# A change to a kernel

A Trainium2 kernel in raw Bass. Each change is traced through the code before it is run; then its result is given, and at the end why.

## The inputs

From the reference program:

~~~python
D_MODEL = 2048
BATCH = 1
SEQ = 256
DEPTH = 1
DEC_BATCH = 8
DEC_SEQ = 1
PAST_LEN = 1024
PAGE_SIZE = 128
EPS = 1e-6
NEG_INF = -1e30
F32 = jnp.float32
POOL_WINDOWS = (2, 4, 8, 16)
POOL_GROUP = D_MODEL // 8
POOL_WIDTH = POOL_GROUP * len(POOL_WINDOWS)
POOL_HIST = max(POOL_WINDOWS) - 1
DIL_CONFIGS = ((128, 1), (512, 4), (2048, 16))
N_DIL = len(DIL_CONFIGS)
DIL_HEAD_DIM = 128
DIL_HEADS = D_MODEL // 256
DIL_WIDTH = DIL_HEADS * DIL_HEAD_DIM
DIL_BLOCK = 128
GLA_HEADS = 4
GLA_KEY_WIDTH = D_MODEL // 2
GLA_VAL_WIDTH = D_MODEL
GLA_DK = GLA_KEY_WIDTH // GLA_HEADS
GLA_DV = GLA_VAL_WIDTH // GLA_HEADS
GLA_RANK = 16
GLA_TAU = 16.0
GLA_CHUNK = 64
N_BRANCH = 3
COL_SIZES = (POOL_WIDTH,) + (DIL_WIDTH,) * (3 * N_DIL) + (GLA_KEY_WIDTH, GLA_KEY_WIDTH, GLA_VAL_WIDTH, GLA_VAL_WIDTH, GLA_RANK, N_BRANCH * D_MODEL)
N_IN = sum(COL_SIZES)
REL_BUCKETS = 32
REL_MAX_DIST = 2048
N_REL_HEADS = N_DIL * DIL_HEADS
MEM_LEN = 256
X_HEADS = 4
D_FF = 11 * D_MODEL // 4
~~~

The reference program's inputs, by name, type and shape:

~~~text
x_prompt: float32 [1, 256, 2048]
x_sample: float32 [8, 1, 2048]
state_pool: float32 [1, 8, 15, 1024]
cache_dil1_kv: float32 [1, 8, 128, 2, 8, 128]
cache_dil2_kv: float32 [1, 8, 512, 2, 8, 128]
cache_dil3_kv: float32 [1, 8, 1024, 2, 8, 128]
state_gla: float32 [1, 8, 4, 256, 512]
cache_mem_kv: float32 [1, 8, 256, 2, 4, 256]
state_ffn_conv: float32 [1, 8, 2, 11264]
mem_prompt: float32 [1, 256, 2048]
rel_bias: float32 [32, 24]
norm_mix_pre: float32 [1, 2048]
norm_mix_post: float32 [1, 2048]
w_in: float32 [1, 2048, 22544]
pool_w: float32 [1, 4, 256, 256]
pool_scale: float32 [1, 1024]
gla_w_a2: float32 [1, 16, 1024]
gla_b_a: float32 [1, 1024]
gla_norm: float32 [1, 2048]
w_br_pool: float32 [1, 1024, 2048]
w_br_dil: float32 [1, 1024, 2048]
w_br_gla: float32 [1, 2048, 2048]
w_mix_out: float32 [1, 2048, 2048]
norm_x_pre: float32 [1, 2048]
norm_x_post: float32 [1, 2048]
norm_mem: float32 [1, 2048]
w_xq: float32 [1, 2048, 1024]
w_xkv: float32 [1, 2048, 2048]
w_xo: float32 [1, 1024, 2048]
norm_ffn_pre: float32 [1, 2048]
norm_ffn_post: float32 [1, 2048]
w_up: float32 [1, 2048, 11264]
conv_w: float32 [1, 3, 11264]
conv_b: float32 [1, 11264]
w_down: float32 [1, 5632, 2048]
~~~

## The kernel

This version passes the check below. Parts that the changes do not touch are left out, as marked.

~~~python
from contextlib import ExitStack
import numpy as np
import concourse.bass as bass
from concourse import mybir
from concourse.alu_op_type import AluOpType as ALU
F32 = mybir.dt.float32
F32R = mybir.dt.float32r
ACT = mybir.ActivationFunctionType
AX = mybir.AxisListType
ds = bass.ds
P = 128
D = 2048
NP = 256
NS = 8
T = NP + NS
KB = D // P
SLOT = KB * P
RING = 3
# ... lines 19 to 28 left out
DILS = (1, 4, 16)
DSLOTS = (128, 128, 64)
CACHE = (128, 512, 1024)
SSEEN = sum(DSLOTS)
H = 8
E = 128
# ... lines 35 to 43 left out
        self.sem, self.names = sem, names.split()
# ... lines 45 to 51 left out
    def at(self, name, body=0):
        return self.sem, body * self.n + (self.n + self.names.index(name) + 1)
class Phase:
    def __init__(self, book, slots, outs, bodies):
        self.c0, self.slots, self.outs = book["c"], slots, outs
# ... lines 57 to 70 left out
    def saved(self, k, i=0):
        b = self.outs[k]
        return self.evac[b], i * self.outs.count(b) + (self.base[b] + self.outs[:k].count(b) + 2)
    def before(self, b, i=0):
        return self.evac[b], i * self.outs.count(b) + (self.base[b] + 1)
def build(nc, A):
    with ExitStack() as ctx:
        def sem(name):
            return ctx.enter_context(nc.semaphore(name))
# ... lines 80 to 85 left out
        def at(name, shape, off, dt=F32):
            return nc.alloc_sbuf_tensor_at(name, shape, dtype=dt, offset=off, align_bytes=8)
# ... lines 88 to 90 left out
        R_YH, R_YL = (region(FH * TB) for _ in range(2))
# ... lines 92 to 94 left out
        R_Z = region(21984)
# ... lines 96 to 148 left out
        kcache = at("k_cache", [P, NS, E], yt3)
# ... lines 150 to 175 left out
        hm_hi = at("memory_normed_hi", [P, KB, NP], R_YH, F32R)
        hm_lo = at("memory_normed_lo", [P, KB, NP], R_YL, F32R)
# ... lines 178 to 181 left out
        acc = at("squares_sum", [P, T], R_Z + 16384)
# ... lines 183 to 204 left out
        cg = at("ffn_gate", [P, 3, T], R_Z + 9152)
# ... lines 206 to 220 left out
        projected = sem("slots_projected")
# ... lines 222 to 226 left out
        PH_GLA_B = Phase(book, 6, [1, 2, 0, 1, 2, 0], 4)
# ... lines 228 to 237 left out
        THREE = [0, 1, 2]
        PH_MO = Phase(book, 3, THREE, 5)
        PH_MO_E = Phase(book, 1, [0], 1)
        PH_KV = Phase(book, 3, [1, 2, 0], 5)
# ... lines 242 to 246 left out
        for half in range(2):
# ... lines 248 to 251 left out
        def steps(name, names):
            counted.append(Steps(sem(name), names))
            return counted[-1]
# ... lines 255 to 265 left out
        V_GLA = steps("vector_gla", "qs0 qs1 kh0 ks0 kh1 ks1 khtok vtok0 vtok1 S0_0 S0_1 S1_0 S1_1 S2_0 S2_1 S3_0 S3_1")
        P_GLA = steps("tensor_gla", "t_kh a t_v0 t_v1 t_vs o0a u0 o1a i1 u1 i2 u2 i3 u3")
        G_GLA = steps("gpsimd_gla", "mask")
        A_GT = steps("scalar_gla_tail", " ".join(f"sd{b}_{t}" for b in range(NS) for t in range(2))
                     + " os sq root yh0 yh1 yh2 yh3")
        V_GT = steps("vector_gla_tail", " ".join(f"sn{b}_{t}" for b in range(NS) for t in range(2))
# ... lines 272 to 282 stand in the diff
        V_DE = steps("vector_dil_branch_end", "add0 add1 add2 add3")
        A_PO = steps("scalar_pool", "h0 d0 h1 d1 h2 d2 h3 d3 " + " ".join(f"y{t}" for t in range(8)))
        V_PO = steps("vector_pool", "pos cinv " + " ".join(
            (f"l{g - 1} ua{g - 1} ub{g - 1} " if g else "") + " ".join(f"w{g}_{k}" for k in range(g + 1))
            + f" f{g} dp{g} ds{g}" for g in range(4)) + " l3 ua3 ub3")
        P_PO = steps("tensor_pool", "h0 h1 o0 h2 o1 h3 o2 " + " ".join(f"w{t}" for t in range(7)) + " o3")
# ... lines 289 to 300 left out
        V_OUT = {"mix": steps("vector_mix_out", "acc0 acc1 acc2"), "mix_end": steps("vector_mix_out_end", "acc0"),
                 "xo": steps("vector_xo", " ".join(f"acc{k}" for k in range(6))),
                 "xo_end": steps("vector_xo_end", "acc0 acc1 acc2 acc3"),
                 "down": steps("vector_down", "acc0 acc1 acc2"), "down_end": steps("vector_down_end", "acc0")}
        A_OUT = {"down": steps("scalar_down", "sq0 sq1 sq2"), "down_end": steps("scalar_down_end", "sq0")}
# ... lines 306 to 318 left out
        P_KV = steps("tensor_mem_kv", "t0 t1 t2")
# ... lines 320 to 328 left out
        V_X = steps("vector_x", x_names(["mx mxs rc n0 n1", "k0 k1 k2 k3", "ol k4 k5 k6 k7", "smx smxs src sn", "", "ols"]))
# ... lines 330 to 332 left out
        P_H = steps("tensor_conv_history", "h0 h1 h2 h3")
# ... lines 334 to 344 stand in the diff
        V_Y = steps("vector_y", "c0 c1 c2 c3 c4 " + " ".join(f"y{c} z{c}" for c in range(4)))
# ... lines 346 to 348 left out
        bt_in = sem("bias_table_loaded")
        dq_st = sem("dil_q_stored")
        bs_in = sem("bias_sample_loaded")
        k_in = sem("k_cache_loaded")
        v_in = sem("v_cache_loaded")
        qb_in = sem("q_spread_loaded")
        kv_st = [sem(f"kv{g}_stored") for g in range(3)]
        qs_st = [sem(f"qkv_sample{g}_stored") for g in range(3)]
# ... lines 357 to 370 left out
        def split_hi(act, p, j, i=0, ahead=RING):
            r = p.s(j + ahead)
            act.wait_ge(projected, p.c(j, i) + 1)
            act.wait_ge(slot_loaded[r], (p.third(j, i) + 2) * 16)
            nc.scalar.activation(w_hi[:, r, :], raw[:, r, :], ACT.Copy).then_inc(hi_ready, 1)
        def split_lo(dve, p, j, i=0, ahead=RING):
            r = p.s(j + ahead)
            dve.wait_ge(hi_ready, p.c(j, i) + RING + 1)
            dve.wait_ge(projected, p.c(j, i) + 1)
            nc.vector.tensor_tensor(w_lo[:, r, :], raw[:, r, :], w_hi[:, r, :].bitcast(F32),
                                    ALU.subtract).then_inc(lo_ready, 1)
# ... lines 382 to 387 left out
        def product(pe, p, j, k, i, blocks, last=True, first=True, fresh=True, cols=T):
            if fresh:
                pe.wait_ge(lo_ready, p.c(j, i) + RING + 1)
            r, out = p.s(j), bank[p.outs[k]][:, 0:cols]
            if first:
                pe.wait_ge(*p.freed(k, i))
            for n, (off, xh, xl) in enumerate(blocks):
                wh, wl = w_hi[:, r, off:off + P], w_lo[:, r, off:off + P]
                nc.tensor.matmul(out, wh, xh, start=first and n == 0, stop=False)
                nc.tensor.matmul(out, wh, xl, start=False, stop=False)
                mm = nc.tensor.matmul(out, wl, xh, start=False, stop=last and n == len(blocks) - 1)
            return mm
        def more(p, j, i):
            return not isinstance(i, int) or p.c(j, i) + RING < SLOTS
        def over(x_hi, x_lo, n=KB, off=0, b0=0, width=P):
            return [(off + k * width, x_hi[:, b0 + k, :], x_lo[:, b0 + k, :]) for k in range(n)]
# ... lines 404 to 410 left out
        def wait_loop(pool, *waits):
            for s, value in waits:
                pool.wait_ge(s, value)
            pool.sem_inc(gpsimd_turns, 1)
        def wait_here(sp, *waits):
            for s, value in waits:
                sp.wait_ge(s, value)
            sp.sem_inc(sp_turns, 1)
# ... lines 419 to 421 left out
        def _(sp):
# ... lines 423 to 426 left out
            with sp.Fori(0, 4) as h:
                for j in range(12):
                    kind, t = [("q", 0), ("q", 1), ("k", 0), ("k", 1)][j] if j < 4 else ("vr"[j // 8], j % 4)
# ... lines 430 to 442 left out
            for j, src in enumerate([bg_src(12), gate_src(2, 15), bg_src(13), bg_src(14), bg_src(15)]):
                load(sp, PH_GLA_E, j, 0, src)
# ... lines 445 to 447 left out
            def cache_rows(g, kv, h):
# ... lines 449 to 455 stand in the diff
                wait_here(sp, P_DT.at("pvs", h - 1))
                for g in range(3):
                    src, n = cache_rows(g, 1, h)
                    sp.dma_start(vcache[0:n, g, :, :], src).then_inc(v_in, 16)
            def bias_load(h):
                wait_here(sp, V_DIL.at("b0_2", h - 1))
                sp.dma_start(btab[:, :, :], d_btab[:, ds(h, 1)].rearrange("g a q k -> q (g a) k")).then_inc(bt_in, 16)
            def dil_loads(h, first):
                for j in range(9):
                    if not first:
                        if j == 2:
# ... lines 467 to 473 stand in the diff
                            sp.wait_ge(bt_made, 48)
# ... lines 475 to 477 left out
                    if j == 8:
                        k_load(h, 0)
# ... lines 480 to 493 left out
            def dil_last(j):
                if j == 1:
                    k_load(7, 1)
                if j == 2:
                    v_load(7)
                if j == 3:
                    k_load(7, 2)
            pair_branch_loads(PH_DIL_G, PH_DIL_B, PH_DIL_E, 1, A["w_br_dil"][0], dil_last)
            sp.wait_ge(*G_DT.at("st2", 7))
            sp.wait_ge(*P_DT.at("pvs", 7))
            sp.dma_start(ptok[:, :], A["state_pool"][0].rearrange("b r c -> (b r) c")).then_inc(ph_in, 16)
# ... lines 505 to 556 left out
        def _(pool):
# ... lines 558 to 597 left out
            def gla_tail(h):
                for b in range(4):
                    ss_load(h, b)
                for b in range(8):
                    wait_loop(pool, V_GT.at(f"sn{b}_1", h))
# ... lines 603 to 614 left out
            def dil_group(h, g, step):
# ... lines 616 to 622 stand in the diff
                wait_loop(pool, (A_DT if g == 2 else A_DIL).at(f"kv{g}", h))
# ... lines 624 to 637 left out
            def dil_tail(h):
                dil_group(h, 2, G_DT("st2"))
                wait_loop(pool, V_DT.at("sbn", h - 1))
# ... lines 641 to 643 left out
            with pool.Fori(1, 8) as h:
                dil_tail(h - 1)
                dil_body(h)
            dil_tail(7)
            pool.wait_ge(*P_DT.at("pvs", 7))
            nc.gpsimd.memset(u_ctx[:, :, 0:UP], 0.0)
            nc.gpsimd.memset(u_ctx[:, :, US - 1:US], 0.0).then_inc(G_PO("zero"), 1)
            pool.dma_start(A["pool_s"][0][:, 0:14, :], A["state_pool"][0][:, 1:15, :]).then_inc(po_out, 16)
# ... lines 652 to 658 left out
            def k_half(h, half):
                for b in range(4 * half, 4 * half + 4):
                    pool.dma_start(kc2[:, b, :, :], mem_cache[0, h, :, b]).then_inc(kc_in[half], 16)
# ... lines 662 to 681 left out
            for c in range(4):
                pool.wait_ge(*V_Y.at(f"z{c}"))
                pool.wait_ge(*A_Y.at(f"y{c}"))
                cols = slice(c * 512, c * 512 + 512)
# ... lines 686 to 690 left out
        def _(act):
# ... lines 692 to 694 left out
            for name, r0 in groups:
                src = A[name].rearrange("l (t p) -> (l t) p", p=P)
# ... lines 697 to 842 left out
            for j in range(5):
                act.wait_ge(projected, p.c(j) + 1)
                if j == 1:
                    act.wait_ge(*p.saved(0))
# ... lines 847 to 850 left out
            def dil_body(h, tail, first=False):
                p = PH_DIL
                for j in range(9):
                    g = j // 3
                    act.wait_ge(projected, p.c(j, h) + 1)
                    if first and j == 0:
                        act.wait_ge(*PH_GLA_E.saved(4))
                    act.wait_ge(*(P_DT if g == 2 else P_DIL).at(f"qs{g}", h - 1))
# ... lines 859 to 866 stand in the diff
                        copy(kvtok[:, g, :, :, :].rearrange("p v m e -> p (v m e)"), bank[6][:, :])\
                            .then_inc(A_DIL(f"kv{g}"), 1)
                    if j == 8:
                        for n, (sc, st, mx) in enumerate(((s1, 0, "mx1"), (s0, 1, "mx0"))):
                            act.wait_ge(*V_DIL.at(mx, h))
                            flat = sc[:, :, :].rearrange("p g k -> p (g k)")
                            nc.scalar.activation(flat, flat, ACT.Exp, bias=dst[:, st:st + 1],
                                                 accum_out=dst[:, 2 + st:3 + st]).then_inc(A_DIL(("e1", "e0")[n]), 1)
            def dil_tail(k, h):
# ... lines 876 to 883 left out
                        copy(pT[:, g, :], bank[3 + g][:, 0:384]).then_inc(A_DT(f"pt{g}"), 1)
# ... lines 885 to 899 stand in the diff
            with act.Fori(1, 8) as h:
                dil_body(h, lambda k: dil_tail(k, h - 1))
            def pair_gates(p_g, p_b, p_e, ring, tail):
                for j in range(4):
                    act.wait_ge(projected, p_g.c(j) + 1)
                    nc.scalar.activation(ring[:, j, :], bank[p_g.outs[j]][:, 0:T], ACT.Sigmoid)\
# ... lines 906 to 912 stand in the diff
                        act.wait_ge(projected, p_b.c(j, i) + 1)
                        if j % 3:
                            q, r = j // 3, j % 3 - 1
                            k = 4 * q + 2 + r
                            act.wait_ge(*p_b.saved(4 * q + r, i))
# ... lines 918 to 1015 left out
            def kv_tile(p, j, i, before):
                act.wait_ge(projected, p.c(j, i) + 1)
                act.wait_ge(*before)
                copy(kvr[:, j, :], bank[p.outs[j]][:, 0:NP]).then_inc(evac[p.outs[j]], 1)
                split_hi(act, p, j, i)
# ... lines 1021 to 1080 left out
            for j in range(2):
                for r in range(2):
                    xo_tile(PH_XO_E, "xo_end", j, r, 0)
                split_hi(act, PH_XO_E, j)
            norm(1, PC_FPRE)
            for half, (up, up_e, down, down_e) in enumerate(PH_FFN):
# ... lines 1087 to 1092 stand in the diff
                    else:
                        before = V_F[half].at("lo0", 6)
                    act.wait_ge(*before)
                    c = (cg, cv)[kind][:, q, :]
# ... lines 1097 to 1109 stand in the diff
                for j in range(2):
                    conv(up_e, A_FE[half], V_FE[half], j, 0, 21)
                def down_tile(p, S, k, i, n):
                    for r in range(2):
                        act.wait_ge(projected, p.c(2 * k + r, i) + 1)
                        if r and half == 0:
# ... lines 1116 to 1118 left out
                        if r and half == 1:
                            act.wait_ge(*p.saved(k, i))
                            act.wait_ge(*(V_OUT["down"].at(f"acc{k}", i - 1) if S == "down" else V_OUT["down"].at("acc0", 4)))
                            nc.scalar.activation(sqr[:, k:k + 1, :], merged[:, ds(n, 1), :], ACT.Square)\
                                .then_inc(A_OUT[S](f"sq{k}"), 1)
                with act.Fori(0, 4) as i:
                    for k in range(3):
                        down_tile(down, "down", k, i, i * 3 + k)
                for k in range(3):
                    down_tile(down, "down", k, 4, 12 + k)
# ... lines 1129 to 1134 left out
        def _(pe):
# ... lines 1136 to 1287 left out
            def dil_turn(h, g, st):
                pe.wait_ge(*PH_DIL.saved(3 * g + 2, h))
                pe.wait_ge(*(A_DT.at("kv2", h - 1) if g == 0 else A_DIL.at(f"kv{g - 1}", h)))
                for v in range(2):
                    for m in range(2):
                        mm = turn(bank[6][:, (2 * v + m) * P:(2 * v + m + 1) * P],
                                  qkvT[:, 3 * g + 1 + v, m * P:m * P + P], P)
                mm.then_inc(st(f"kv{g}"), 1)
                pe.wait_ge(*(V_DT.at("yl", h - 1) if g == 0 else V_DT.at("yls", h - 1) if g == 1 else V_DIL.at("qk1", h)))
                for v in range(3):
                    mm = turn(bank[7][0:NS, v * P:v * P + P], qkvT[:, 3 * g + v, NP:T], P)
                mm.then_inc(st(f"qs{g}"), 1)
            def dil_body(h, tail):
                for j in range(9):
                    product(pe, PH_DIL, j, j, h, H_BLOCKS).then_inc(projected, 1)
                    if j == 4:
                        pe.wait_ge(*V_DIL.at("qk0", h))
# ... lines 1305 to 1312 stand in the diff
                if k == 1:
                    pe.wait_ge(*V_DIL.at("n0", h))
                    for g in range(3):
                        for n, src in enumerate((s0[:, g, :], s1[:, g, 0:P], s1[:, g, P:NP])):
                            mm = turn(bank[3 + g][:, n * P:n * P + P], src, P)
                        mm.then_inc(P_DT(f"pt{g}"), 1)
                if k == 2:
                    pe.wait_ge(*A_DT.at("kv2", h))
                    pe.wait_ge(*V_DT.at("qk2", h))
                    pe.wait_ge(*A_DT.at("pt2", h))
                    pe.wait_ge(*V_DT.at("pt1", h))
                    for g in range(3):
                        nc.tensor.matmul(bank[7][:, 0:NP], kvtok[:, g, 1, 0, :], pT[:, g, 0:NP], start=g == 0, stop=False,
                                         skip_group_check=True)
# ... lines 1327 to 1346 stand in the diff
                    for g in range(3):
                        nc.tensor.matmul(bank[7][:, 32:40], vnew[:, g, :], pdiag[:, g, :], start=g == 0, stop=False,
                                         skip_group_check=True)
                    for g in range(3):
                        n = DSLOTS[g]
# ... lines 1352 to 1358 left out
            def pair_products(p_g, p_b, p_e, x_hi, x_lo, tail, ready):
# ... lines 1360 to 1366 stand in the diff
                def pair(p, j, k, i):
                    for r in range(2):
                        mm = product(pe, p, j, k + r, i, over(x_hi, x_lo, 8, r * P, 0, 2 * P), fresh=r == 0)
                    mm.then_inc(projected, 1)
                with pe.Fori(0, 3) as i:
                    for q in range(2):
                        pair(p_b, 3 * q, 4 * q, i)
                        for r in range(2):
                            product(pe, p_b, 3 * q + 1 + r, 4 * q + 2 + r, i, H_BLOCKS).then_inc(projected, 1)
# ... lines 1376 to 1412 left out
            with pe.Fori(0, 3) as i:
                for j in range(3):
                    product(pe, PH_MO, j, j, i, MERGED_BLOCKS).then_inc(projected, 1)
# ... lines 1416 to 1420 left out
            with pe.Fori(3, 5) as i:
                for j in range(3):
                    product(pe, PH_MO, j, j, i, MERGED_BLOCKS).then_inc(projected, 1)
            product(pe, PH_MO_E, 0, 0, 0, MERGED_BLOCKS).then_inc(projected, 1)
            def norm(n, last_acc):
# ... lines 1426 to 1431 stand in the diff
                        out = bank[3 + t % 3]
# ... lines 1433 to 1443 left out
            def kv_tile(p, Pt, j, i):
                product(pe, p, j, j, i, MEM_BLOCKS, cols=NP).then_inc(projected, 1)
            def kv_turn(p, Pt, j, i, before):
                pe.wait_ge(*p.saved(j, i))
                pe.wait_ge(*before)
                for m in range(2):
                    mm = turn(bank[6][:, m * P:m * P + P], kvr[:, j, m * P:m * P + P], P)
# ... lines 1451 to 1457 stand in the diff
                        kv_turn(PH_KV, P_KV, 2, i - 1, V_KV.at("t1", i - 1))
# ... lines 1459 to 1461 left out
            kv_tile(PH_KV_E, P_KE, 0, 0)
            kv_turn(PH_KV, P_KV, 2, 4, V_KV.at("t1", 4))
# ... lines 1464 to 1469 left out
            def x_piece(p, h):
                if p == 0:
                    for t in range(2):
                        pe.wait_ge(*PH_XQ.saved(2 * h + t))
# ... lines 1474 to 1554 left out
            for half, (up, up_e, down, down_e) in enumerate(PH_FFN):
                with pe.Fori(0, 7) as i:
                    for j in range(6):
                        product(pe, up, j, j, i, H_BLOCKS).then_inc(projected, 1)
                for j in range(2):
                    product(pe, up_e, j, j, 0, H_BLOCKS).then_inc(projected, 1)
# ... lines 1561 to 1568 stand in the diff
                if half == 1:
                    for c in range(5):
# ... lines 1571 to 1593 left out
        def _(dve):
# ... lines 1595 to 1600 left out
            nc.vector.tensor_copy(sbias_all[:, 0:SSEEN + 3], bank[6][0:8, 0:SSEEN + 3]).then_inc(V_SET("sb"), 1)
# ... lines 1602 to 1732 left out
            for j in range(5):
                if j != 1:
                    n = (0, None, 1, 2, 0)[j]
                    saved = [PH_GLA_B.saved(1, 3), None, PH_GLA_B.saved(3, 3), PH_GLA_B.saved(5, 3), p.saved(1)][j]
# ... lines 1737 to 1741 left out
            def dil_bias(h, g):
                dve.wait_ge(*P_DIL.at(f"s_{g}", h))
# ... lines 1744 to 1746 left out
                nc.vector.scalar_tensor_tensor(out=s1[:, g, :], in0=late, scalar=SC, in1=btab[:, g, :],
                                               op0=ALU.mult, op1=ALU.add).then_inc(V_DIL(f"b1_{g}"), 1)
                nc.vector.scalar_tensor_tensor(out=s0[:, g, :], in0=bank[5][:, g * P:g * P + P], scalar=SC,
                                               in1=btab[:, g, P:NP], op0=ALU.mult, op1=ALU.add)\
                    .then_inc(V_DIL(f"b0_{g}"), 1)
            def dil_qk(h, g, st, saved):
                dve.wait_ge(*(P_DT if g == 2 else P_DIL).at(f"qs{g}", h))
                dve.wait_ge(*saved)
                nc.vector.tensor_copy(qkvs[:, g, :], bank[7][0:NS, 0:384]).then_inc(st(f"qk{g}"), 1)
            def dil_cached(h, g, st):
                n = DSLOTS[g]
                dve.wait_ge(qb_in, h * 48 + (16 * g + 16))
                dve.wait_ge(k_in, h * 48 + (16 * g + 16))
                nc.vector.tensor_tensor(kcache[0:n, :, :], kcache[0:n, :, :], qspread[0:n, :, :], ALU.mult)\
                    .then_inc(st(f"m{g}"), 1)
                dve.wait_ge(*st.at(f"m{g}", h))
                nc.vector.tensor_reduce(sct[0:n, g, :], kcache[0:n, :, :], AX.X, ALU.add).then_inc(st(f"sc{g}"), 1)
            def dil_body(h, tail):
                p = PH_DIL
                for j in range(9):
                    split_lo(dve, p, j, h)
# ... lines 1768 to 1775 stand in the diff
                        dil_cached(h, 0, V_DIL)
                    if j == 8:
                        dve.wait_ge(*V_DIL.at("b0_2", h))
                        for n, sc in enumerate((s1, s0)):
                            nc.vector.tensor_reduce(dst[:, n:n + 1], sc[:, :, :].rearrange("p g k -> p (g k)"), AX.X,
                                                    ALU.max, negate=True).then_inc(V_DIL(("mx1", "mx0")[n]), 1)
                        dve.wait_ge(*A_DIL.at("e0", h))
                        nc.vector.reciprocal(dst[:, 4:6], dst[:, 2:4]).then_inc(V_DIL("rc"), 1)
                        dve.wait_ge(*V_DIL.at("rc", h))
# ... lines 1785 to 1803 stand in the diff
                            dve.wait_ge(*V_DT.at(f"nw{g - 1}", h))
                        nc.vector.tensor_tensor_reduce(out=qk_junk[:, :], in0=qkvs[:, g, 0:E], in1=qkvs[:, g, E:2 * E],
                                                       scale=1.0, scalar=0.0, op0=ALU.mult, op1=ALU.add,
# ... lines 1807 to 1813 stand in the diff
                    dve.wait_ge(*P_DT.at("pst", h - 1))
                    nc.vector.scalar_tensor_tensor(out=ssamp[:, 0:SSEEN], in0=bank[7][0:NS, 0:SSEEN], scalar=SC,
                                                   in1=bsamp[:, 0:SSEEN], op0=ALU.mult, op1=ALU.add)\
                        .then_inc(V_DT("sb"), 1)
                    nc.vector.scalar_tensor_tensor(out=ssamp[:, SSEEN:SSEEN + 3], in0=snew[:, 0:3], scalar=SC,
                                                   in1=bsamp[:, SSEEN:SSEEN + 3], op0=ALU.mult, op1=ALU.add)\
                        .then_inc(V_DT("sbn"), 1)
                    dve.wait_ge(*V_DT.at("sbn", h))
                    nc.vector.tensor_reduce(dss[:, 0:1], ssamp[:, 0:SSEEN + 3], AX.X, ALU.max, negate=True)\
                        .then_inc(V_DT("smx"), 1)
                    dve.wait_ge(*A_DT.at("se", h))
                    nc.vector.reciprocal(dss[:, 2:3], dss[:, 1:2]).then_inc(V_DT("src"), 1)
                    dve.wait_ge(*V_DT.at("src", h))
                    nc.vector.tensor_scalar(ssamp[:, 0:SSEEN + 3], ssamp[:, 0:SSEEN + 3], dss[:, 2:3], None, ALU.mult)\
                        .then_inc(V_DT("sn"), 1)
                    dve.wait_ge(*V_DT.at("sn", h))
# ... lines 1830 to 1836 stand in the diff
                                            y_hi[:, row, NP:T].bitcast(F32), ALU.subtract).then_inc(V_DT("yls"), 1)
            dil_body(0, lambda k: None)
            with dve.Fori(1, 8) as h:
                dil_body(h, lambda k: dil_tail(k, h - 1))
            def pair_sums(p_g, p_b, p_e, ring, tmp, tail, B, E_):
# ... lines 1842 to 1848 stand in the diff
                    for r in range(2):
                        dve.wait_ge(*gate_wait(g0 + r))
                        if S is E_ and s0 == 0:
                            dve.wait_ge(*B.at(f"add{r + 2}", 2))
                        else:
                            dve.wait_ge(*S.at(f"add{(s0 + r + 2) % 4}", i if s0 else i - 1))
                        nc.vector.tensor_tensor(tmp[:, r, :], ring[:, g0 + r, :], bank[p.outs[k + r]][:, 0:T], ALU.mult)\
                            .then_inc(evac[p.outs[k + r]], 1)
                        dve.wait_ge(*p.saved(k + r, i))
                        m = merged[:, ds(n + r, 1), :]
                        nc.vector.tensor_tensor(m, m, tmp[:, r:r + 1, :], ALU.add).then_inc(S(f"add{s0 + r}"), 1)
# ... lines 1860 to 1885 left out
            for j in range(8):
# ... lines 1887 to 1894 left out
                src = u
                dve.wait_ge(*A_PO.at(f"h{g}"))
                for k in range(g + 1):
# ... lines 1898 to 1902 left out
                    src = wsum[k % 2]
# ... lines 1904 to 1927 left out
            nc.vector.memset(acc[:, :], 0.0).then_inc(V_MH("zero"), 1)
            dve.wait_ge(*V_MH.at("zero"))
            def add_squares(p, S, j, k, i, before):
                dve.wait_ge(*p.saved(k, i))
                dve.wait_ge(*before)
# ... lines 1933 to 1940 stand in the diff
                            .then_inc(V_MM("var"), 1)
# ... lines 1942 to 1946 left out
            for t in range(KB):
                dve.wait_ge(*A_MM.at(f"hi{t}"))
                nc.vector.scalar_tensor_tensor(out=hm_lo[:, t, :], in0=bank[3 + t % 4][:, 0:NP], scalar=param(PC_MEM, t),
                                               in1=hm_hi[:, t, :].bitcast(F32), op0=ALU.mult, op1=ALU.subtract)\
# ... lines 1951 to 1958 stand in the diff
                    dve.wait_ge(*wait)
# ... lines 1960 to 1993 left out
            def kv_tile(p, j, i, key=None):
                split_lo(dve, p, j, i)
                if key:
                    dve.wait_ge(*p.saved(j, i))
                    nc.vector.tensor_copy(key[0][:, key[1]:key[1] + 1, :], kvr[:, j:j + 1, :]).then_inc(V_KK(f"k{j}"), 1)
# ... lines 1999 to 2066 left out
            for s, pieces in enumerate(X_ORDER):
                if s < 8:
                    split_lo(dve, PH_XQ, s)
# ... lines 2070 to 2076 stand in the diff
                        before = V_OUT["xo"].at(f"acc{(k + 5) % 6}", i if k else i - 1)
# ... lines 2078 to 2083 stand in the diff
            for j in range(2):
                xo_slot(PH_XO_E, "xo_end", j, 0)
# ... lines 2086 to 2090 left out
            dve.wait_ge(*V_H.at("h3"))
            for half, (up, up_e, down, down_e) in enumerate(PH_FFN):
# ... lines 2093 to 2099 stand in the diff
                    def tap(k, out, src):
                        return nc.vector.scalar_tensor_tensor(out=out, in0=src, scalar=param(PC_CW + 88 * k + col, n),
# ... lines 2102 to 2107 left out
                    if kind:
                        dve.wait_ge(*S.at(f"g{q}", i))
                        dve.wait_ge(*p.saved(j, i))
                        v = cv[:, q:q + 1, :]
                        nc.vector.tensor_tensor(v, cg[:, q:q + 1, :], v, ALU.mult).then_inc(V(f"m{q}"), 1)
# ... lines 2113 to 2118 stand in the diff
                for j in range(2):
                    conv(up_e, A_FE[half], V_FE[half], j, 0, 21)
                def down_tile(p, S, k, i, n):
                    for r in range(2):
                        if more(p, 2 * k + r, i):
                            split_lo(dve, p, 2 * k + r, i)
                        elif r:
                            dve.wait_ge(projected, p.c(2 * k + r, i) + 1)
                        if r and half == 1:
# ... lines 2128 to 2130 left out
                            dve.wait_ge(*A_OUT[S].at(f"sq{k}", i))
                            if S == "down":
                                dve.wait_ge(*V_OUT[S].at(f"acc{(k + 2) % 3}", i if k else i - 1))
                            else:
                                dve.wait_ge(*V_OUT["down"].at("acc2", 4))
# ... lines 2136 to 2139 left out
                        down_tile(down, "down", k, i, i * 3 + k)
                for k in range(3):
                    down_tile(down, "down", k, 4, 12 + k)
# ... lines 2143 to 2182 left out
def kernel(**inputs):
# ... lines 2184 to 2186 left out
    arrays, A = {}, {}
    for name in _INS + ["onehot"]:
        a = np.ascontiguousarray(inputs[name]) if name != "onehot" else bias_onehot()
        arrays[f"in_{name}"] = a
        A[name] = nc.dram_tensor(f"in_{name}", a.shape, mybir.dt.from_np(a.dtype), kind="ExternalInput").ap()
    for name, shape in _OUTS:
        A[name] = nc.dram_tensor(f"out_{name}", shape, F32, kind="ExternalOutput").ap()
# ... lines 2194 to 2196 left out
~~~

## The check

Each version is built for the chip and then run in the instruction-level simulator with its race detector on. The run must end, and the outputs must be finite and agree with the reference within bounds. A version can fail by a data race, a semaphore race, a deadlock, NaN or inf, wrong values, a read of memory that it has not written, or a refusal by the build. The simulator fills memory that was never written with NaN and refuses most reads of bytes that still belong to an earlier tile.

## Change 1, to the kernel above

~~~diff
--- before.py
+++ after.py
@@ -272,11 +272,11 @@
                      + " var rstd on osr yl0 yl1 yl2 yl3")
         P_GT = steps("tensor_gla_tail", " ".join(f"os{b}" for b in range(NS)) + " ssq")
         A_DIL = steps("scalar_dil", "kv0 kv1 e1 e0")
-        V_DIL = steps("vector_dil", "b1_0 b0_0 qk0 b1_1 b0_1 m0 sc0 qk1 b1_2 b0_2 mx1 mx0 rc n1 n0 m1 sc1")
-        P_DIL = steps("tensor_dil", "s_0 kv0 qs0 s_1 kv1 qs1 s_2")
+        V_DIL = steps("vector_dil", "b1_0 b0_0 qk0 b1_1 b0_1 m0 sc0 b1_2 b0_2 qk1 mx1 mx0 rc n1 n0")
+        P_DIL = steps("tensor_dil", "s_0 kv0 qs0 s_1 s_2 kv1 qs1")
         G_DIL = steps("gpsimd_dil", "st0 st1")
         A_DT = steps("scalar_dil_tail", "kv2 pt0 pt2 yh se ps0 ps1 yhs")
-        V_DT = steps("vector_dil_tail", "qk2 pt1 yl m2 sc2 nw0 nw1 nw2 vn sb sbn smx src sn dg0 dg1 dg2 yls")
+        V_DT = steps("vector_dil_tail", "qk2 pt1 m1 sc1 yl nw0 nw1 nw2 vn m2 sc2 sb sbn smx src sn dg0 dg1 dg2 yls")
         P_DT = steps("tensor_dil_tail", "kv2 qs2 pt0 pt1 pt2 pv sct pst pvs")
         G_DT = steps("gpsimd_dil_tail", "st2")
         V_DB = steps("vector_dil_branch", "add0 add1 add2 add3")
@@ -334,11 +334,11 @@
         V_H = steps("vector_conv_history", "h0 h1 h2 h3")
         A_F, V_F, A_FE, V_FE = [], [], [], []
         for half in range(2):
-            A_F.append(steps(f"scalar_ffn{half}", " ".join(f"c{2 * q} c{2 * q + 1} n{2 * q + 1} g{q} hi{q}" for q in range(3))
-                             .replace("c0 c1", "c0 n0 c1").replace("c2 c3", "c2 n2 c3").replace("c4 c5", "c4 n4 c5")))
+            A_F.append(steps(f"scalar_ffn{half}", " ".join(f"c{2 * q} n{2 * q} g{q} c{2 * q + 1} n{2 * q + 1} hi{q}"
+                                                        for q in range(3))))
             V_F.append(steps(f"vector_ffn{half}", " ".join(
                 f"s{2 * q} r{2 * q} w{2 * q} s{2 * q + 1} r{2 * q + 1} w{2 * q + 1} m{q} lo{q}" for q in range(3))))
-            A_FE.append(steps(f"scalar_ffn{half}_end", "c0 n0 c1 n1 g0 hi0"))
+            A_FE.append(steps(f"scalar_ffn{half}_end", "c0 n0 g0 c1 n1 hi0"))
             V_FE.append(steps(f"vector_ffn{half}_end", "s0 r0 w0 s1 r1 w1 m0 lo0"))
         P_Y = steps("tensor_y", "c0 c1 c2 c3 c4 " + " ".join(f"y{c}" for c in range(4)))
         A_Y = steps("scalar_y", " ".join(f"y{c}" for c in range(4)))
@@ -449,7 +449,7 @@
                 n = DSLOTS[g]
                 return caches[g][:, 0:CACHE[g]:DILS[g], kv, ds(h, 1), :].rearrange("b s a e -> s b (a e)"), n
             def k_load(h, g):
-                wait_here(sp, V_DT.at("sc2", h - 1) if g == 0 else V_DIL.at(f"sc{g - 1}", h))
+                wait_here(sp, V_DT.at("sc2", h - 1) if g == 0 else V_DIL.at("sc0", h) if g == 1 else V_DT.at("sc1", h))
                 src, n = cache_rows(g, 0, h)
                 sp.dma_start(kcache[0:n, :, :], src).then_inc(k_in, 16)
             def v_load(h):
@@ -467,7 +467,7 @@
                             k_load(h - 1, 1)
                         if j == 3:
                             v_load(h - 1)
-                        if j == 4:
+                        if j == 5:
                             k_load(h - 1, 2)
                     if j == 5:
                         if first:
@@ -616,7 +616,8 @@
                 new = A[f"dil{g + 1}_s"][0]
                 wait_loop(pool, (V_DT if g == 2 else V_DIL).at(f"qk{g}", h))
                 pool.dma_start(d_q[ds(h, 1), g].rearrange("a b e -> (a b) e"), qkvs[:, g, 0:E]).then_inc(dq_st, 16)
-                wait_loop(pool, (dq_st, h * 48 + (16 * g + 16)), V_DT.at("m2", h - 1) if g == 0 else V_DIL.at(f"m{g - 1}", h))
+                wait_loop(pool, (dq_st, h * 48 + (16 * g + 16)), V_DT.at("m2", h - 1) if g == 0
+                          else V_DIL.at("m0", h) if g == 1 else V_DT.at("m1", h))
                 row = d_q[ds(h, 1), g].rearrange("a b e -> a (b e)")
                 pool.dma_start(qspread[:, :, :].rearrange("p b e -> p (b e)"), row.to_broadcast([P, NS * E]))\
                     .then_inc(qb_in, 16)
@@ -859,8 +860,8 @@
                     copy(qkvT[:, j, :], bank[p.outs[j]][:, 0:T]).then_inc(evac[p.outs[j]], 1)
                     split_hi(act, p, j, h)
                     tail(j)
-                    if j in (3, 7):
-                        g = (3, 7).index(j)
+                    if j in (3, 8):
+                        g = (3, 8).index(j)
                         act.wait_ge(*P_DIL.at(f"kv{g}", h))
                         act.wait_ge(*G_DIL.at(f"st{g}", h - 1))
                         act.wait_ge(*P_DT.at("pv", h - 1))
@@ -885,15 +886,15 @@
                 if k == 2:
                     act.wait_ge(*P_DT.at("pv", h))
                     copy(y_hi[:, ds(h, 1), 0:NP], bank[7][:, None, 0:NP]).then_inc(A_DT("yh"), 1)
-                if k == 4:
+                if k == 5:
                     act.wait_ge(*V_DT.at("smx", h))
                     nc.scalar.activation(ssamp[:, 0:SSEEN + 3], ssamp[:, 0:SSEEN + 3], ACT.Exp, bias=dss[:, 0:1],
                                          accum_out=dss[:, 1:2]).then_inc(A_DT("se"), 1)
-                if k == 5:
+                if k == 6:
                     act.wait_ge(*P_DT.at("pst", h))
                     copy(psT[:, 0:2, :].rearrange("p g b -> p (g b)"), bank[7][:, 0:16]).then_inc(A_DT("ps0"), 1)
                     copy(psT[0:64, 2, :], bank[7][0:64, 16:24]).then_inc(A_DT("ps1"), 1)
-                if k == 6:
+                if k == 7:
                     act.wait_ge(*P_DT.at("pvs", h))
                     copy(y_hi[:, ds(h, 1), NP:T], bank[7][:, None, 32:40]).then_inc(A_DT("yhs"), 1)
             dil_body(0, lambda k: None, True)
@@ -906,7 +907,7 @@
                         .then_inc(evac[p_g.outs[j]], 1)
                     split_hi(act, p_g, j)
                     tail(j)
-                for k in range(4, 7):
+                for k in range(4, 8):
                     tail(k)
                 with act.Fori(0, 3) as i:
                     for j in range(6):
@@ -1087,6 +1088,10 @@
                 def conv(p, S, V, j, i, n):
                     kind, q = j % 2, j // 2
                     col = half * FH + kind * FT
+                    if kind:
+                        act.wait_ge(*p.saved(j - 1, i))
+                        g = cg[:, q, :]
+                        nc.scalar.activation(g, g, ACT.Gelu_apprx_tanh).then_inc(S(f"g{q}"), 1)
                     act.wait_ge(projected, p.c(j, i) + 1)
                     if V is V_F[half]:
                         before = V.at(f"lo{q}", i - 1)
@@ -1097,13 +1102,10 @@
                     nc.scalar.activation(c, bank[p.outs[j]][:, 0:T], ACT.Identity, scale=param(PC_CW + 176 + col, n),
                                          bias=param(PC_CB + col, n)).then_inc(S(f"c{j}"), 1)
                     copy(unew[:, ds(n + col, 1), :], bank[p.outs[j]][:, None, NP - 2:T]).then_inc(S(f"n{j}"), 1)
-                    split_hi(act, p, j, i)
                     if kind:
-                        act.wait_ge(*p.saved(j - 1, i))
-                        g = cg[:, q, :]
-                        nc.scalar.activation(g, g, ACT.Gelu_apprx_tanh).then_inc(S(f"g{q}"), 1)
                         act.wait_ge(*V.at(f"m{q}", i))
                         copy(y_hi[:, ds(n, 1), :], cv[:, q:q + 1, :]).then_inc(S(f"hi{q}"), 1)
+                    split_hi(act, p, j, i)
                 with act.Fori(0, 7) as i:
                     for j in range(6):
                         conv(up, A_F[half], V_F[half], j, i, i * 3 + j // 2)
@@ -1305,8 +1307,8 @@
                     tail(j)
                     if j % 3 == 2:
                         dil_scores(h, j // 3)
-                    if j in (3, 7):
-                        dil_turn(h, (3, 7).index(j), P_DIL)
+                    if j in (3, 8):
+                        dil_turn(h, (3, 8).index(j), P_DIL)
             def dil_tail(k, h):
                 if k == 0:
                     dil_turn(h, 2, P_DT)
@@ -1327,20 +1329,20 @@
                         mm = nc.tensor.matmul(bank[7][:, P:NP], kvtok[:, g, 1, 1, :], pT[:, g, NP:384], start=False,
                                               stop=g == 2, skip_group_check=True)
                     mm.then_inc(P_DT("pv"), 1)
-                if k == 4:
+                if k == 5:
                     pe.wait_ge(*V_DT.at("sc2", h))
                     for g in range(3):
                         n = DSLOTS[g]
                         mm = turn(bank[7][0:NS, g * P:g * P + n], sct[0:n, g, :], n)
                     mm.then_inc(P_DT("sct"), 1)
-                if k == 5:
+                if k == 6:
                     pe.wait_ge(*V_DT.at("sn", h))
                     for g in range(3):
                         n = DSLOTS[g]
                         mm = nc.tensor.matmul(bank[7][0:n, NS * g:NS * g + NS], ssamp[:, g * P:g * P + n],
                                               ident[0:NS, 0:NS], start=True, stop=True)
                     mm.then_inc(P_DT("pst"), 1)
-                if k == 6:
+                if k == 7:
                     pe.wait_ge(*A_DT.at("ps1", h))
                     pe.wait_ge(*V_DT.at("dg2", h))
                     pe.wait_ge(v_in, h * 48 + 48)
@@ -1360,7 +1362,7 @@
                 for j in range(4):
                     product(pe, p_g, j, j, 0, H_BLOCKS).then_inc(projected, 1)
                     tail(j)
-                for k in range(4, 7):
+                for k in range(4, 8):
                     tail(k)
                 for s, v in ready:
                     pe.wait_ge(s, v)
@@ -1426,6 +1428,7 @@
                 pe.wait_ge(*last_acc)
                 nc.tensor.matmul(bank[7][:, 0:T], ones[:, :], acc[:, :], start=True, stop=True).then_inc(P_N[n]("sum"), 1)
                 if n == 0:
+                    product(pe, PH_KV, 0, 0, 0, over(hm_hi, hm_lo), cols=NP).then_inc(projected, 1)
                     pe.wait_ge(x2_in, 64)
                     for t in range(KB):
                         pe.wait_ge(*(V_N[0].at(f"x{t - 3}") if t >= 3 else V_MM.at("lo15")))
@@ -1451,7 +1454,8 @@
                 mm.then_inc(Pt(f"t{j}"), 1)
             def kv_body(i):
                 for j in range(3):
-                    kv_tile(PH_KV, P_KV, j, i)
+                    if j or not isinstance(i, int):
+                        kv_tile(PH_KV, P_KV, j, i)
                     if j:
                         kv_turn(PH_KV, P_KV, j - 1, i, V_KV.at(f"t{(j + 1) % 3}", i if j == 2 else i - 1))
                     elif not isinstance(i, int):
@@ -1561,8 +1565,13 @@
                 def down_slot(p, k, r, i):
                     product(pe, p, 2 * k + r, k, i, over(y_hi, y_lo, FH // 2, 0, r * FH // 2), first=r == 0,
                             last=r == 1).then_inc(projected, 1)
-                pe.wait_ge(*V_FE[half].at("lo0"))
-                with pe.Fori(0, 5) as i:
+                pe.wait_ge(*V_F[half].at("lo2", 6))
+                for k in range(3):
+                    for r in range(2):
+                        if k == 0 and r == 1:
+                            pe.wait_ge(*V_FE[half].at("lo0"))
+                        down_slot(down, k, r, 0)
+                with pe.Fori(1, 5) as i:
                     for k in range(3):
                         for r in range(2):
                             down_slot(down, k, r, i)
@@ -1768,8 +1777,8 @@
                     tail(j)
                     if j % 3 == 2:
                         dil_bias(h, j // 3)
-                    if j in (3, 7):
-                        g = (3, 7).index(j)
+                    if j in (3, 8):
+                        g = (3, 8).index(j)
                         dve.wait_ge(*V_DT.at("vn", h - 1))
                         dil_qk(h, g, V_DIL, G_DIL.at(f"st{g}", h - 1))
                     if j == 5:
@@ -1785,19 +1794,18 @@
                         for n, sc in enumerate((s1, s0)):
                             nc.vector.tensor_scalar(sc[:, :, :], sc[:, :, :], dst[:, 4 + n:5 + n], None, ALU.mult)\
                                 .then_inc(V_DIL(("n1", "n0")[n]), 1)
-                        dil_cached(h, 1, V_DIL)
             def dil_tail(k, h):
                 if k == 0:
                     dil_qk(h, 2, V_DT, G_DT.at("st2", h - 1))
                 if k == 1:
                     dve.wait_ge(*P_DT.at("pt1", h))
                     nc.vector.tensor_copy(pT[:, 1, :], bank[4][:, 0:384]).then_inc(V_DT("pt1"), 1)
+                    dil_cached(h, 1, V_DT)
                 if k == 2:
                     dve.wait_ge(*A_DT.at("yh", h))
                     row = ds(h, 1)
                     nc.vector.tensor_tensor(y_lo[:, row, 0:NP], bank[7][:, None, 0:NP], y_hi[:, row, 0:NP].bitcast(F32),
                                             ALU.subtract).then_inc(V_DT("yl"), 1)
-                    dil_cached(h, 2, V_DT)
                     dve.wait_ge(*V_DT.at("qk2", h))
                     for g in range(3):
                         if g:
@@ -1807,7 +1815,9 @@
                                                        accum_out=snew[:, g:g + 1]).then_inc(V_DT(f"nw{g}"), 1)
                     dve.wait_ge(*P_DT.at("pvs", h - 1))
                     nc.vector.tensor_copy(vnew[:, :, :], qkvs[:, :, 2 * E:3 * E]).then_inc(V_DT("vn"), 1)
-                if k == 4:
+                if k == 3:
+                    dil_cached(h, 2, V_DT)
+                if k == 5:
                     dve.wait_ge(*P_DT.at("sct", h))
                     dve.wait_ge(*V_DT.at("nw2", h))
                     dve.wait_ge(bs_in, h * 16 + 16)
@@ -1830,7 +1840,7 @@
                     for g in range(3):
                         nc.vector.tensor_scalar(pdiag[:, g, :], ident[0:NS, 0:NS], ssamp[:, SSEEN + g:SSEEN + g + 1],
                                                 None, ALU.mult).then_inc(V_DT(f"dg{g}"), 1)
-                if k == 6:
+                if k == 7:
                     dve.wait_ge(*A_DT.at("yhs", h))
                     row = ds(h, 1)
                     nc.vector.tensor_tensor(y_lo[:, row, NP:T], bank[7][:, None, 32:40],
@@ -1842,7 +1852,7 @@
                 for j in range(4):
                     split_lo(dve, p_g, j)
                     tail(j)
-                for k in range(4, 7):
+                for k in range(4, 8):
                     tail(k)
                 def pair(p, j, k, i, g0, n, S, s0, gate_wait):
                     dve.wait_ge(projected, p.c(j, i) + 1)
@@ -1933,8 +1943,8 @@
                 nc.vector.tensor_tensor(acc[:, :], acc[:, :], sqr[:, k % 3, :], ALU.add).then_inc(V_OUT[S](f"acc{k}"), 1)
             def mix_body(i):
                 for j in range(3):
+                    add_squares(PH_MO, "mix", j, j, i, V_OUT["mix"].at(f"acc{(j + 2) % 3}", i if j else i - 1))
                     split_lo(dve, PH_MO, j, i)
-                    add_squares(PH_MO, "mix", j, j, i, V_OUT["mix"].at(f"acc{(j + 2) % 3}", i if j else i - 1))
                     if isinstance(i, int) and j == 2:
                         dve.wait_ge(*A_MM.at("s1"))
                         nc.vector.tensor_scalar(mstat[:, 2:4], mstat[:, 0:2], 1.0 / D, EPS, ALU.mult, ALU.add)\
@@ -1951,8 +1961,8 @@
                     .then_inc(V_MM(f"lo{t}"), 1)
             with dve.Fori(3, 5) as i:
                 mix_body(i)
+            add_squares(PH_MO_E, "mix_end", 0, 0, 0, V_OUT["mix"].at("acc2", 4))
             split_lo(dve, PH_MO_E, 0)
-            add_squares(PH_MO_E, "mix_end", 0, 0, 0, V_OUT["mix"].at("acc2", 4))
             def norm(n, g_post, g_pre):
                 V, A_, Pn = V_N[n], A_N[n], P_N[n]
                 def root(tag, name, wait):
@@ -2070,7 +2080,6 @@
                 for p, h in pieces:
                     x_piece(p, h)
             def xo_slot(p, S, j, i):
-                split_lo(dve, p, j, i)
                 for r in range(2):
                     k = 2 * j + r
                     if S == "xo":
@@ -2078,6 +2087,7 @@
                     else:
                         before = V_OUT[S].at(f"acc{k - 1}") if k else V_OUT["xo"].at("acc5", 1)
                     add_squares(p, S, j, k, i, before)
+                split_lo(dve, p, j, i)
             with dve.Fori(0, 2) as i:
                 for j in range(3):
                     xo_slot(PH_XO, "xo", j, i)
@@ -2093,7 +2103,6 @@
                 def conv(p, S, V, j, i, n):
                     kind, q = j % 2, j // 2
                     col = half * FH + kind * FT
-                    split_lo(dve, p, j, i)
                     c, u = (cg, cv)[kind][:, q, :], bank[p.outs[j]]
                     dve.wait_ge(*S.at(f"n{j}", i))
                     old = hist[:, :, ds(n + col, 1)].rearrange("p (b r) a -> p r (b a)", r=2)
@@ -2113,6 +2122,7 @@
                         dve.wait_ge(*S.at(f"hi{q}", i))
                         nc.vector.tensor_tensor(y_lo[:, ds(n, 1), :], v, y_hi[:, ds(n, 1), :].bitcast(F32), ALU.subtract)\
                             .then_inc(V(f"lo{q}"), 1)
+                    split_lo(dve, p, j, i)
                 with dve.Fori(0, 7) as i:
                     for j in range(6):
                         conv(up, A_F[half], V_F[half], j, i, i * 3 + j // 2)
~~~

### Trace

**Step 1. Hunks in order.**
- Step names: `V_DIL` loses `m1 sc1`, with `qk1` after `b0_2`. `P_DIL` puts `s_2` before `kv1 qs1`. `V_DT` gains `m1 sc1` and moves `m2 sc2` after `vn`. `A_F`/`A_FE` are reordered.
- SP: `k_load` for g=2 waits on `V_DT` `sc1`; in `dil_loads` that call moves from j==4 to j==5.
- Pool: the `qspread` reload for g=2 waits on `V_DT` `m1`.
- ACT: the group-1 `kvtok` copy moves from j=7 to j=8; tails 4, 5, 6 become 5, 6, 7; the trailing range becomes 4..7; the FFN Gelu moves before `c{j}` and `split_hi` goes last.
- PE: turn 1 moves to j=8 and the tails shift; the first `PH_KV` product moves into `norm(0)`; the down phase peels i=0.
- DVE: `qk1` moves to j=8, `dil_cached(h,1)` to tail 1, `dil_cached(h,2)` to tail 3, with later tails shifted; in the mix, xo and FFN bodies `split_lo` moves last.

**Step 2. Do the new name lists match the issue order?** DVE body: j=2 gives `b1_0 b0_0`, j=3 `qk0`, j=5 `b1_1 b0_1 m0 sc0`, j=8 `b1_2 b0_2 qk1 mx1 mx0 rc n1 n0`, which is the list. DVE tail: k=0 `qk2`; k=1 `pt1 m1 sc1`; k=2 `yl nw0 nw1 nw2 vn`; k=3 `m2 sc2`; k=5 `sb` to `dg2`; k=7 `yls`. PE at j=8 issues `s_2`, then `kv1 qs1`. ACT FFN per q: even `c n`, odd `g c n hi`. All agree.

**Step 3. Bank 7 under the shifted tails.** `sct` now comes at k=5, after PE's `qk0` wait at j==4. `pst` waits on `sn`, and `pvs` on `ps1` and `dg2`. The group-1 turn at j=8 waits on `V_DT.at("yls", h - 1)`, which DVE issues at j=7. The group-2 turn waits on `qk1`. Each new writer waits for the previous reader.

**Step 4. Which weight does a split at position j need?** `split_hi` waits on `slot_loaded[r]` at `(p.third(j, i) + 2) * 16`, with slot `p.s(j + 3)`. `split_lo` waits on `hi_ready` at `p.c(j, i) + 4`. Position j therefore needs the load of slot c(j)+3. The five `PH_GLA_E` loads numbered 0..4 face five bodies j=0..4, so load j fills slot j.

**Step 5. The steady-state dilated loop, middle trip h=3.** DVE at j=0 needs load 3 and at j=1 load 4. It then runs tail(1), with `m1` and `sc1` for head 2. That needs `k_in` at 2*48+32, from `k_load(2, 1)` issued at SP's j==2, whose wait on `sc0` was met in the previous body. It also needs `qb_in` at 128, from Pool's group 1, which follows `qk1`. SP blocks at j==5 in `k_load(2, 2)` on `sc1` of head 2, after load 4. DVE therefore reaches `sc1` before it needs load 5 at j=2. Had the call stayed at j==4, load 4 would sit behind a wait that itself needs load 4. With j==5 there is no cycle.

Tail 3 then needs the third `k_in` and `qb_in`. Pool's group 2 waits on `qk2` and `m1`, both issued by then. SP's `k_load(3, 0)` at j==8 waits on `sc2` of head 2, issued by DVE at j=3, while the next load behind it is first needed at j=6. The loop runs.

**Step 6. The last head, h=7.** Its tails run in the gate phase `PH_DIL_G`. DVE has:

`for j in range(4): split_lo(dve, p_g, j); tail(j)`

SP serves that phase through `pair_branch_loads(..., dil_last)`. `dil_last` is outside every hunk: at j==1 `k_load(7, 1)`, at j==2 `v_load(7)`, at j==3 `k_load(7, 2)`. But `k_load` itself changed, so `k_load(7, 2)` now waits on `V_DT.at("sc1", 7)`. Before the change it waited on `V_DIL`'s `sc1`, produced at j=8 of head 7's own body. Now `sc1` of head 7 is produced in `tail(1)` of the gate phase.

Is the wait too early? `wait_here` is `sp.wait_ge`, so SP's later loads stand behind it.
- If `dil_last(3)` runs before the load of gate slot 3: DVE at gate j=0 runs `split_lo(p_g, 0)`, which needs slot 3 split by ACT, hence loaded. SP holds that load behind `sc1`. DVE never reaches `tail(1)`.
- If it runs after the load of slot 3: the next load is the first slot of `PH_DIL_B`, global slot 4 from the gate base. DVE at gate j=1 runs `split_lo(p_g, 1)` before `tail(1)`, and that needs slot 4. ACT's `split_hi(act, p_g, 1)` waits on its `slot_loaded`, which SP has not issued.

Both placements close the same cycle: SP waits for `sc1`; `sc1` stands behind `split_lo` on DVE's queue; `split_lo` waits for `hi_ready`; ACT waits for `slot_loaded`; that load stands behind SP's wait. The Trainium skill's debugging page names an unsatisfiable set of semaphore waits as a usual cause of a kernel-level hang.

**Step 7. Could the left-out body of `pair_branch_loads` avoid it?** Its lines are not printed. An escape would need `dil_last(3)` to come after the load of slot 4. The four gate slots, and the engines calling `tail(j)` for j in 0..3 of the gates, point to the gate loop. The later branch slots run under `Fori(0, 3)` with a runtime i, where a call for head 7 would repeat. The old positions 1, 2, 3 against 2, 3, 4 in `dil_loads` fit a call after load j; the new j==5 would then need position 4, which `dil_last` does not have.

**Step 8. The early `PH_KV` product.** It reads `hm_hi` and `hm_lo` before the printed `V_MM.at("lo15")` wait. PE has already waited on `last_acc`. DVE issues the `lo{t}` loop before `Fori(3, 5)` and the end accumulation, so its queue puts `lo15` ahead; the Trainium skill calls VectorE strict FIFO. ACT's writes are covered because each `lo{t}` waited on `hi{t}`. Output bank 1 differs from norm's banks 3..5 and 7. `kv_body` omits j=0 for an integer i; the calls themselves are left out.

**Step 9. The peeled down slot.** Slot (0, 0) reads blocks 0..10 if FH is 22. `V_F[half].at("lo2", 6)` covers tiles up to 6*3+2 = 20. Slot (0, 1) waits for `lo0` of `V_FE`, which covers tile 21. Six slots are peeled and `Fori(1, 5)` does the rest, so five trips remain.

**Step 10. `split_lo` and `split_hi` moved last.** The FFN odd body: ACT's Gelu waits on `saved(j - 1)`, issued by DVE in the previous conv. `hi` waits on `m{q}`, which DVE issues before its `split_lo`. PE runs three slots ahead, so product j is not blocked by the split at j. In `add_squares` and `xo_slot`, `saved` depends on product j, already split. No cycle is seen.

**Step 11. Weighing.** The one fault found is the unmoved `k_load(7, 2)` in `dil_last`, whose wait now points into the gate phase behind splits that need SP's own next load. It depends on no timing and comes before the later phases. The forecast is a hang at the end of the dilated branch. The remaining doubt is the unprinted placement inside `pair_branch_loads`.

Verdict before the run: it deadlocks (chance of passing: 13 in 100).

### Result

The version deadlocked.

~~~text
DeadlockException: Deadlock detected!
simulate(): machine quiescent with 9 timeline(s) still parked — deadlock:
  Core 0: ACT waits for SP, SP waits for DVE, DVE waits for ACT.
  The program has branches, so an instruction said to be still to come may never run.
  Core 0: ACT is stuck at I-2965 (Activation, kernel.py:375): slot1_loaded (Sem101) is 832 and must be >= 848. SP I-568 (DMACopy, kernel.py:386) would add 16, but comes 6 instructions after I-548, where SP is stuck; 29 more instructions would add to it.
  Core 0: SP is stuck at I-548 (EventSemaphore, just before kernel.py:454): vector_dil_tail (Sem129) is 161 and must be >= 164. DVE I-15400 (TensorCopy, kernel.py:1802) would add 1, but comes 2 instructions after I-15397, where DVE is stuck; 18 more instructions would add to it.
  Core 0: DVE is stuck at I-15397 (EventSemaphore, just before kernel.py:380): weights_hi_ready (Sem103) is 157 and must be >= 158. ACT I-2965 (Activation, kernel.py:375) would add 1, but ACT is stuck at it; 99 more instructions would add to it.
  Core 0: PE is stuck at I-8683 (EventSemaphore, just before kernel.py:1327): scalar_dil_tail (Sem128) is 65 and must be >= 67. ACT I-2967 (Activation, kernel.py:851) would add 1, but comes 1 instruction after I-2965, where ACT is stuck; 6 more instructions
~~~

## Trying a fix

Step 6's second placement holds: SP's 164 on `vector_dil_tail` is `sc1` of head 7, DVE's 158 is gate j=1's `split_lo`, ACT's 848 the load of that slot. DVE must issue `sc1` before that split; so `tail(j)` goes first in `pair_sums`, keeping `k_load(7, 2)`'s guard.

~~~diff
--- before.py
+++ after.py
@@ -1851,6 +1851,6 @@
             def pair_sums(p_g, p_b, p_e, ring, tmp, tail, B, E_):
                 for j in range(4):
+                    tail(j)
                     split_lo(dve, p_g, j)
-                    tail(j)
                 for k in range(4, 8):
                     tail(k)
~~~

`tail(1)` needs PE's `pt1` and the second `k_in` and `qb_in`, none behind gate split 1. Then `sc1` frees SP, the next load frees ACT, and `split_lo` follows. Tails 2 and 3 wait on ACT, PE and Pool work that needs no later gate split. The risks are the other branch that likely shares `pair_sums`, whose tail is not printed, and later phases not yet run, above all the early `PH_KV` product. Passing is likelier than not. Chance of passing: 80 in 100.

The patched version passed the check.

The run confirms that with `tail(j)` ahead of `split_lo` the cycle is gone and the later phases pass in the simulator; the patched version was not run on a chip. The patch cures the fault. It gives up the early split at all four gate positions, though by the trace only j=1 needed the swap; that narrower patch was not run. "DVE must issue `sc1` before that split" is too strong: `k_load(7, 2)` on another queue would also break the cycle.

## Why change 1 failed

The deciding rule is from the code and the message: each queue stops at an unmet wait. Before the change `sc1` belonged to `V_DIL` and was issued at j=8 of head 7's own body, ahead of the gate phase's splits. The Trainium skill's debugging page lists unsatisfiable semaphore waits as a cause of hangs, so a chip would hang too.

The trace in hindsight. Step 6 decided it, by the true cause. The message settles its open placement, the second one, and with it step 7's doubt about `pair_branch_loads`, which rested on left-out lines.

Step 9: "so five trips remain" is false; `Fori(1, 5)` runs i = 1 to 4, four trips.

Step 10: "PE runs three slots ahead" holds as a bound: the split at position j prepares slot j+3, so PE can run at most three positions past the last split. Its claim about who issues `saved` in the FFN rests on left-out lines.

No second fault showed. The patched version keeps the changes of steps 8 to 10 and passes the simulator, which tests none of them alone.

To carry over. When a step moves from a loop body into its delayed tail, trace every wait on it in the last trip's epilogue: a load queue must not wait for a step that stands, directly or through other queues, behind work needing a load which that queue issues only after the wait.
